# A change to a kernel

A Trainium2 kernel in raw Bass. Each change is traced through the code before it is run; then its result is given, and at the end why.

## The inputs

From the reference program:

~~~python
D_MODEL = 1024
BATCH = 1
SEQ = 1024
DEPTH = 2
DEC_BATCH = 8
DEC_SEQ = 1
PAST_LEN = 2048
PAGE_SIZE = 128
N_MIXERS = 2
N_ATTN_LAYERS = (DEPTH + 1) // 2
N_CONV_LAYERS = DEPTH // 2
N_HEADS = 16
HEAD_DIM = D_MODEL // N_HEADS
CONV_WIDTH = 3
D_FF = -(-8 * D_MODEL // (3 * 256)) * 256
Q_BLOCK = 128
RMS_EPS = 1e-6
FORGET_BIAS_INIT = 3.0
NEG_INF = -1e30
kernel_name = "fox_shortconv_hybrid_step"
_drawn_inputs = setup_inputs
def setup_inputs(seed: int = 0) -> dict:
    key = jax.random.key(seed)
    ks = jax.random.split(key, 24)
    n_pages = PAST_LEN // PAGE_SIZE
    n_used = DEC_BATCH * n_pages
    n_pool = n_used + (n_used + 3) // 4
    f32 = jnp.float32
    nrm = lambda k, shape, scale: jax.random.normal(k, shape, f32) * scale
    page_table = jax.random.permutation(ks[6], n_pool)[:n_used].reshape(DEC_BATCH, n_pages).astype(jnp.int32)
    return {
        "x_prompt": nrm(ks[0], (BATCH, SEQ, D_MODEL), 1.0),
        "x_sample": nrm(ks[1], (DEC_BATCH, DEC_SEQ, D_MODEL), 1.0),
        "cache_k": nrm(ks[2], (N_ATTN_LAYERS, n_pool, PAGE_SIZE, N_HEADS, HEAD_DIM), 1.0),
        "cache_v": nrm(ks[3], (N_ATTN_LAYERS, n_pool, PAGE_SIZE, N_HEADS, HEAD_DIM), 1.0),
        "cache_logf": jax.nn.log_sigmoid(FORGET_BIAS_INIT + nrm(ks[4], (N_ATTN_LAYERS, n_pool, PAGE_SIZE, N_HEADS), 1.0)),
        "state_conv": nrm(ks[5], (N_CONV_LAYERS, DEC_BATCH, CONV_WIDTH - 1, D_MODEL), 1.0),
        "page_table": page_table,
        "norm_mix": 1.0 + nrm(ks[7], (DEPTH, D_MODEL), 0.02),
        "norm_ffn": 1.0 + nrm(ks[8], (DEPTH, D_MODEL), 0.02),
        "w_ffn_in": nrm(ks[9], (DEPTH, D_MODEL, 2 * D_FF), D_MODEL ** -0.5),
        "w_ffn_out": nrm(ks[10], (DEPTH, D_FF, D_MODEL), D_FF ** -0.5),
        "norm_final": 1.0 + nrm(ks[11], (D_MODEL,), 0.02),
        "attn_w_qkvf": nrm(ks[12], (N_ATTN_LAYERS, D_MODEL, 3 * D_MODEL + N_HEADS), D_MODEL ** -0.5),
        "attn_b_f": FORGET_BIAS_INIT + nrm(ks[13], (N_ATTN_LAYERS, N_HEADS), 0.1),
        "attn_w_o": nrm(ks[14], (N_ATTN_LAYERS, D_MODEL, D_MODEL), D_MODEL ** -0.5),
        "conv_w_in": nrm(ks[15], (N_CONV_LAYERS, D_MODEL, 3 * D_MODEL), D_MODEL ** -0.5),
        "conv_kernel": nrm(ks[16], (N_CONV_LAYERS, CONV_WIDTH, D_MODEL), CONV_WIDTH ** -0.5),
        "conv_w_out": nrm(ks[17], (N_CONV_LAYERS, D_MODEL, D_MODEL), D_MODEL ** -0.5),
    }
def setup_inputs(seed=0):
    import zlib
    import numpy as np
    out = dict(_drawn_inputs(seed))
    spreads = {}
    factors = {}
    for name, (base, spread) in spreads.items():
        noise = np.random.default_rng([zlib.crc32(name.encode()), seed]).standard_normal(out[name].shape)
        drawn = base * np.exp(spread * noise) if base else spread * noise
        out[name] = __import__('jax').numpy.asarray(drawn.astype(out[name].dtype))
    for name, factor in factors.items():
        out[name] = (out[name] * factor).astype(out[name].dtype)
    return out
~~~

## The kernel

This version passes the check below. Parts that the changes do not touch are left out, as marked.

~~~python
from contextlib import ExitStack, contextmanager
import concourse.bass as bass
from concourse import mybir
F32 = mybir.dt.float32
F32R = mybir.dt.float32r
BF16 = mybir.dt.bfloat16
I32 = mybir.dt.int32
ALU = mybir.AluOpType
ACT = mybir.ActivationFunctionType
X_AXIS = mybir.AxisListType.X
P = 128
NEG_INF = -1e30
# ... lines 13 to 37 left out
):
    _, S, D = x_prompt.shape
    NSEQ = x_sample.shape[0]
    _, POOL, PAGE, H, DH = cache_k.shape
    NPG = page_table.shape[1]
    DFF = w_ffn_out.shape[1]
    T = S + NSEQ
    KT = D // P
    TT = S // P
    NB = 3
    TB = T // NB
    BANK = 512
    NPAIR = H // 2
    QS = DH ** -0.5
    NPAGES = NSEQ * NPG
    KSLOT, VSLOT = 3, 3
    HID = DFF // P
    CHUNKS = [6, 6, 5, 5]
    UNITS = [(7, 0), (7, 1), (6, 0), (6, 1), (5, 0), (5, 1), (4, 0), (4, 1), (3, 0), (2, 0), (1, 0), (0, 0)]
# ... lines 57 to 69 stand in the diff
    assert DH * 2 == P and NPG == 16 and NPAGES == P and sum(CHUNKS) == HID
    x_tok = x_prompt.rearrange("o (t p) d -> p (o t) d", p=P)
    x_smp = x_sample.rearrange("b o d -> (b o) d")
    k_pages = cache_k.rearrange("l g p h d -> (l g) p (h d)")
    v_pages = cache_v.rearrange("l g p h d -> (l g) p (h d)")
    logf_pages = cache_logf.rearrange("l g p h -> (l g) (p h)")
    w_qkvf = attn_w_qkvf.rearrange("l k n -> (l k) n")
    w_o = attn_w_o.rearrange("l k n -> (l k) n")
    w_cin = conv_w_in.rearrange("l k n -> (l k) n")
    w_cout = conv_w_out.rearrange("l k n -> (l k) n")
    w_in = [w_ffn_in[l, :, :] for l in range(2)]
# ... lines 81 to 89 left out
    with ctx:
# ... lines 91 to 94 left out
        PS = ctx.enter_context(nc.psum_tensor("PS", [P, 8 * BANK], F32))
# ... lines 96 to 112 left out
        ones = sb("ones", [P, P], F32)
# ... lines 114 to 117 left out
        s_bias = sb("s_bias", [P, H, NPAGES], F32, att)
# ... lines 119 to 129 left out
        pages_sb = sb("pages_sb", [1, NPAGES], I32, att)
        with ExitStack() as front:
# ... lines 132 to 141 left out
            lf = sb("lf", [P, PAGE * H], F32, front)
            lc = sb("lc", [P, PAGE * H], F32, front)
# ... lines 144 to 156 left out
            tot = sb("tot", [P, H], F32, front)
            mask_f = sb("mask_f", [P, P], F32, front)
        with ExitStack() as loop:
            vpage = sb("vpage", [P, VSLOT, D], F32, loop)
            kpage = sb("kpage", [P, KSLOT, D], F32, loop)
            q_bc = sb("q_bc", [P, D], F32, loop)
            s_raw = sb("s_raw", [P, NPG, H], F32, loop)
# ... lines 164 to 183 left out
            z = sb("z", [P, NPG + 1, H], F32, loop)
            ps = sb("ps", [P, NPG + 1, H], F32, loop)
# ... lines 186 to 219 left out
        lf_in = sem("lf_in")
# ... lines 221 to 251 left out
        lgt = sem("lgt")
        ncd = sem("ncd")
        q4d = [sem(f"q4d{r}") for r in range(3)]
        b7d = sem("b7d")
# ... lines 256 to 261 left out
        lct = sem("lct")
# ... lines 263 to 297 left out
        kin = [sem(f"kin{n}") for n in range(KSLOT)]
        vin = [sem(f"vin{n}") for n in range(VSLOT)]
# ... lines 300 to 349 left out
        def phase(i, n):
            return (NSLOT * i + n - BASE) // PACE, (NSLOT * i + n - BASE) % PACE
# ... lines 352 to 355 left out
        def _(sp):
# ... lines 357 to 379 left out
            def load_q(n):
                if n > 0:
                    sp.wait_ge(w_lod[w_slot(n - 1)], w_count(n - 1))
                sp.dma_start(raw[0][:, :, :], w_tile(w_qkvf, 0, KT, n % 3 * D + n // 3 * P)).then_inc(w_raw[0], 16)
            def load_p(m):
                if m >= VSLOT:
                    sp.wait_ge(vfr, m - VSLOT + 1)
                sp.dma_start(vpage[:, m % VSLOT, :], w_qkvf[m % KT * P:(m % KT + 1) * P, m // KT * D:(m // KT + 1) * D])\
                  .then_inc(vin[m % VSLOT], 16)
            def page_id(n):
                return sp.value_load(pages_sb[0:1, bass.ds(n, 1)], min_val=0, max_val=POOL - 1)
            def load_k(n):
                if n >= KSLOT:
                    sp.wait_ge(kfr, n - KSLOT + 1)
                src = k_pages[bass.ds(page_id(n), 1), :, :].rearrange("a p n -> p (a n)")
                sp.dma_start(kpage[:, n % KSLOT, :], src).then_inc(kin[n % KSLOT], 16)
            def load_v(n):
                m = NPROJ + n
                sp.wait_ge(vfr, m - VSLOT + 1)
                src = v_pages[bass.ds(page_id(n), 1), :, :].rearrange("a p n -> p (a n)")
                sp.dma_start(vpage[:, m % VSLOT, :], src).then_inc(vin[m % VSLOT], 16)
            def load_query(b):
                if b > 0:
                    sp.wait_ge(kml, NPG * b)
                sp.dma_start(q_bc[:, :], q_spill[b:b + 1, :].to_broadcast([P, D])).then_inc(qbi, 16)
            load_q(0)
            sp.wait_ge(rsm, 1)
            sp.wait_ge(hst, 1)
            load_p(0)
            sp.wait_ge(vec_t, 1)
            load_p(1)
            load_p(2)
            for m in range(VSLOT, KT):
                load_p(m)
# ... lines 414 to 419 stand in the diff
            for g in range(KSLOT):
                load_k(g)
            sp.wait_ge(q4d[0], 1)
            for j in range(4):
                sp.dma_start(q_spill[:, 256 * j:256 * (j + 1)], qkv4[0][32 * j:32 * j + NSEQ, :]).then_inc(qsp, 16)
# ... lines 425 to 441 stand in the diff
                    sp.dma_start(dst[:, 256 * j:256 * (j + 1)], qkv4[r][32 * j:32 * j + NSEQ, :]).then_inc(out0, 16)
            def pair(i):
                for n in range(NSLOT):
                    if n == 1 and i < LAST:
                        load_q(3 * i + 5)
                    if n == 5 and i < LAST - 1:
                        load_q(3 * i + 6)
                    if n == 10 and i < LAST - 1:
                        load_q(3 * i + 7)
                    if i == LAST and n == 0:
                        wl[0].value = w_count(3 * NPAIR - 1) - 1
# ... lines 453 to 460 left out
                    if r == PACE - 1 and 1 <= b + 2 < NSEQ:
                        load_query(b + 2)
                    for g in range(NPAGES - KSLOT):
                        if KEY_AT[g] == slot:
                            load_k(g + KSLOT)
                    for m in range(NPROJ + NPAGES - VSLOT):
                        if VAL_AT[m] == slot:
                            if m + VSLOT < NPROJ:
                                load_p(m + VSLOT)
                            else:
                                load_v(m + VSLOT - NPROJ)
# ... lines 472 to 493 left out
            def ffn_loads(l):
                h0 = 0
                for n in CHUNKS:
                    with counted_loop(sp, 0, n, {wl[0]: 1, wl[1]: 1}) as j:
                        load_w(0, w_tile(w_in[l], 0, KT, j * P + h0 * P))
                        load_w(1, w_tile(w_in[l], 0, KT, j * P + (h0 * P + DFF)))
                    out_loads(w_out[l], h0 * P, n)
                    h0 += n
# ... lines 502 to 517 left out
        def _(gp):
# ... lines 519 to 521 left out
            def then(ins):
                ins.then_inc(po, 1)
                gp.wait_ge(po, steps.up())
            gp.memset(xs4[:, :], 0.0).then_inc(x_z, 1)
            gp.memset(eps[:, :], RMS_EPS)
            then(gp.memset(ones[:, :], 1.0))
            gp.affine_select(out=ident[:, :], in_=ones[:, :], compare_op=ALU.is_equal, fill=0.0, base=0,
                             pattern=[[-1, P]], channel_multiplier=1).then_inc(cst, 1)
            then(gp.memset(mask_f[:, :], 0.0))
            gp.affine_select(out=mask_f[:, :], in_=mask_f[:, :], compare_op=ALU.is_ge, fill=NEG_INF, base=0,
                             pattern=[[-1, P]], channel_multiplier=1).then_inc(cst, 1)
            then(gp.affine_select(out=suffix[:, :], in_=ones[:, :], compare_op=ALU.is_ge, fill=0.0, base=0,
                                  pattern=[[-1, P]], channel_multiplier=1))
            then(gp.affine_select(out=suffix[:, :], in_=suffix[:, :], compare_op=ALU.is_ge, fill=0.0, base=NPG - 1,
                                  pattern=[[NPG, NSEQ], [0, NPG]], channel_multiplier=-1))
            then(gp.affine_select(out=owner[:, :], in_=ones[0:NSEQ, :], compare_op=ALU.is_ge, fill=0.0, base=0,
                                  pattern=[[1, P]], channel_multiplier=-NPG))
            gp.affine_select(out=owner[:, :], in_=owner[:, :], compare_op=ALU.is_ge, fill=0.0, base=NPG - 1,
                             pattern=[[-1, P]], channel_multiplier=NPG).then_inc(cst, 1)
            then(gp.memset(sel_id[:, :], 0.0))
            for q in range(4):
                ins = gp.affine_select(out=sel_id[:, :], in_=sel_id[:, :], compare_op=ALU.not_equal, fill=1.0,
                                       base=-32 * q, pattern=[[-1, H]], channel_multiplier=1)
                if q < 3:
                    then(ins)
# ... lines 547 to 555 left out
            gp.tensor_scalar(negd[:, :], sel_id[:, 0:NSEQ], -1.0, -NEG_INF, ALU.add, ALU.mult).then_inc(mfd, 1)
            then(gp.memset(w_lo[0][:, :, :].bitcast(F32), 0.0))
# ... lines 558 to 560 left out
            gp.indirect_dma_start(out=lf[:, :], out_offset=None, in_=logf_pages,
                                  in_offset=bass.IndirectOffsetOnAxis(ap=page_col[:, 0:1], axis=0)).then_inc(lf_in, 16)
# ... lines 563 to 569 left out
            def add_squares(total, tile, first=False):
# ... lines 571 to 573 left out
                gp.tensor_tensor(total, total, tile, ALU.add).then_inc(sqa, 1)
# ... lines 575 to 582 left out
            def multiply(n):
                gp.wait_ge(kin[n % KSLOT], 16 * (n // KSLOT + 1))
                if n % NPG == 0:
                    gp.wait_ge(qbi, 16 * (n // NPG + 1))
                gp.tensor_tensor(kpage[:, n % KSLOT, :], kpage[:, n % KSLOT, :], q_bc[:, :], ALU.mult).then_inc(kml, 1)
# ... lines 588 to 590 left out
            def v_rows(i):
                gp.wait_ge(tkl, 2 * i + 2)
                gp.wait_ge(ktd, 16 * (i + 1))
                gp.tensor_tensor(tok[:, :, :].rearrange("p t (h d) -> p t h d", d=DH),
                                 v_pack[:, :, :, 0, :].bitcast(F32), v_pack[:, :, :, 1, :].bitcast(F32),
                                 ALU.add).then_inc(vtk, 1)
# ... lines 597 to 600 left out
            def sample_scores(b):
                gp.wait_ge(kfr, NPG * (b + 1))
                if b > 0:
                    gp.wait_ge(sa6, b)
                bias = s_bias[:, :, b * NPG:(b + 1) * NPG].rearrange("p h g -> p g h")
                gp.tensor_tensor(z[:, 0:NPG, :], s_raw[:, :, :], bias, ALU.add).then_inc(zad, 1)
            def multiply_for(slot):
                for n in range(NPAGES):
                    if KEY_AT[n] == slot:
                        multiply(n)
            multiply(0)
            low_q(2)
            multiply(1)
            low_query(0)
            multiply(2)
# ... lines 616 to 621 stand in the diff
                    slot = NSLOT * i + n
                    b, r = phase(i, n)
                    if n == 3:
                        v_rows(i)
                    if n == 1 and i < LAST:
                        low_q(3 * i + 4)
                    if n == 5 and i < LAST:
                        low_q(3 * i + 5)
                    if n == 10 and i < LAST - 1:
                        low_q(3 * i + 6)
                    if n == 13 and i < LAST:
                        low_keys(i + 1)
# ... lines 634 to 644 stand in the diff
                        gp.tensor_tensor(stile[:, :, :], stile[:, :, :],
                                         negd[:, :].unsqueeze(2).to_broadcast([P, NSEQ, H // 4]), ALU.add).then_inc(sn3, 1)
                    multiply_for(slot + 1)
            for i in range(NPAIR):
                pair(i)
            wh[0].value, wh[1].value = w_count(3 * NPAIR - 1), w_count(3 * NPAIR - 2)
            sq.value = sums.value = KT
            low(0)
            low(1)
            z3 = t2[:, 0:T]
            rsc = Count(rs)
            def out_lows(last=False, final=False):
# ... lines 657 to 662 left out
                if final:
                    gp.wait_ge(rs, rsc.up())
                    then(gp.memset(z3, 0.0))
# ... lines 666 to 698 left out
        def _(act):
# ... lines 700 to 703 left out
            def then(ins):
                ins.then_inc(ac, 1)
                act.wait_ge(ac, steps.up())
# ... lines 707 to 713 left out
            then(act.activation(junk[:, :], xs4[:, :], ACT.Square, accum_out=rstd4[:, 0:1]))
# ... lines 715 to 770 left out
            then(act.activation(et[:, :], zt[:, :], ACT.Abs))
# ... lines 772 to 819 left out
            def select(i):
                for h in range(2):
                    r = slice(h * DH, (h + 1) * DH)
                    ins = act.activation(sel[h][r, :], ones[r, :], ACT.Copy, scale=sel_id[r, 2 * i + h:2 * i + h + 1])
# ... lines 824 to 827 left out
            def sample_row(b):
                if b == 0:
                    act.wait_ge(sn4, 1)
                act.activation(z[:, NPG:NPG + 1, :], s_new[:, b:b + 1, :], ACT.Copy).then_inc(zrow, 1)
# ... lines 832 to 871 left out
            act.wait_ge(lgt, 2)
# ... lines 873 to 877 left out
            def sample_new():
                act.wait_ge(sn3, 1)
                for j in range(4):
                    r = slice(32 * j, 32 * (j + 1))
                    ins = act.activation(s_new[r, :, HQ * j:HQ * (j + 1)], stile[r, :, :], ACT.Copy)
                ins.then_inc(sn4, 1)
            def pair(i):
# ... lines 885 to 906 left out
                if i > 0:
                    store_output(i - 1, 0)
                sample(1)
                exponentials(i, 2)
                normalise(i, 7)
                sample(2)
                if not more:
                    high(0)
                exponentials(i, 3)
                total(i, 6)
                sample(3)
# ... lines 918 to 923 stand in the diff
                high_turned(i, 0)
                total(i, 5)
                store_values(i)
                sample(5)
                exponentials(i, 6)
                high_turned(i, 1)
                normalise(i, 5)
                sample(6)
                exponentials(i, 7)
                high_turned(i, 2)
                total(i, 4)
                sample(7)
                exponentials(i, 8)
                high_turned(i, 3)
                normalise(i, 4)
                sample(8)
                exponentials(i, 9)
                output_halves(i, 3)
# ... lines 942 to 949 stand in the diff
                    high(1)
                exponentials(i, 10)
                store_output(i, 3)
                high_turned(i, 5)
                normalise(i, 2)
                sample(10)
                exponentials(i, 11)
                high_turned(i, 6)
                normalise(i, 1)
                sample(11)
                if more:
# ... lines 961 to 1066 left out
        def _(pe):
# ... lines 1068 to 1104 left out
                for t in range(TT):
                    ins = pe.transpose(PS[:, base + t * P:base + (t + 1) * P], xtok[:, t, k * P:(k + 1) * P], ident[:, :])
                ins.then_inc(ftr, 1)
            def gate_step(k):
                pe.wait_ge(alo, k + 1)
                for n, (w, x) in enumerate(((w_hi[0], a_hi), (w_hi[0], a_lo), (w_lo[0], a_hi))):
                    for b in range(2):
                        ins = pe.matmul(bank(6 + b), w[:, k, :], x[:, k, b * BANK:(b + 1) * BANK],
                                        start=k == 0 and n == 0, stop=k == KT - 1 and n == 2)
                if k == KT - 1:
                    ins.then_inc(mm[0], 1)
# ... lines 1116 to 1128 stand in the diff
                                    vpage[:, m % VSLOT, 256 * j:256 * (j + 1)], start=k == 0, stop=k == KT - 1)
                ins.then_inc(vfr, 1)
            turn_x(0)
            turn_x(1)
            pe.wait_ge(wf_in, 16)
            pe.wait_ge(hsd, 1)
            for k in range(KT):
                ins = pe.matmul(PS[0:NSEQ, 0:H], hs[:, k, :], wf[:, k, :], start=k == 0, stop=k == KT - 1)
            pe.wait_ge(vec_d, 1)
# ... lines 1138 to 1146 stand in the diff
                proj_page(m)
            wlo[0].up()
            sq = Count(sqa)
            def sum_squares(total):
                for _ in range(KT):
                    sq.up()
                pe.wait_ge(sqa, sq.value)
                pe.matmul(bank(6), ones[:, :], total[:, 0:BANK], start=True, stop=True)
                pe.matmul(bank(7), ones[:, :], total[:, BANK:S], start=True, stop=True)
                pe.matmul(PS[:, RS_TAIL:RS_TAIL + NSEQ], ones[:, :], total[:, S:T], start=True, stop=True)\
                  .then_inc(rs, 1)
# ... lines 1158 to 1162 left out
            def sample_max(b):
# ... lines 1164 to 1166 left out
                else:
                    pe.wait_ge(q4d[2], 1)
                pe.transpose(PS[0:H, 7 * BANK + S_MAX:7 * BANK + S_MAX + P], zmax[:, :], ident[:, :]).then_inc(sa2, 1)
            def sample_spread(b):
                pe.wait_ge(sa3, b + 1)
                pe.matmul(bank(7, S_SPREAD, S_SPREAD + H), ones[0:H, :], mdiag[:, :], start=True, stop=True)\
                  .then_inc(sa4, 1)
            def sample_sum(b):
                pe.wait_ge(sa7, b + 1)
                for j in range(4):
                    ins = pe.matmul(quadrant(j, S_SUM, S_SUM + 1), psum_s[:, HQ * j:HQ * (j + 1)], ones[:, 0:1],
                                    start=True, stop=True)
                ins.then_inc(sa8, 1)
            def value_page(b, g):
                n = NPROJ + b * NPG + g
                if g == 0:
                    pe.wait_ge(sa6, b + 1)
                pe.wait_ge(vin[n % VSLOT], 16 * (n // VSLOT + 1))
                page_product(g, vpage[:, n % VSLOT, :])
# ... lines 1186 to 1190 left out
            def value_new():
                for j in range(4):
                    pe.matmul(quadrant(j, S_OUT, S_OUT + 256), ps[:, NPG, HQ * j:HQ * (j + 1)],
                              qkv4[2][:, :], start=False, stop=True)
            def sample_turn(b):
                pe.wait_ge(so1, b + 1)
                for c in range(2):
                    ins = pe.transpose(bank(7, S_OUT + c * P, S_OUT + (c + 1) * P), o_rows[:, c * P:(c + 1) * P],
                                       ident[:, :])
                ins.then_inc(so2, 1)
# ... lines 1201 to 1276 left out
            def pair(i):
# ... lines 1278 to 1283 left out
                for n in range(NSLOT):
# ... lines 1285 to 1301 left out
                            fill(1)
                        rest -= 3
                    b, r = phase(i, n)
                    if r == 0 and b > 0:
                        sample_turn(b - 1)
                    if r == 3 and b >= 0:
                        sample_spread(b)
                    if n > TURN:
                        values(i, n - TURN - 1)
                    if n >= TURN:
                        turn_block(i, n - TURN)
# ... lines 1313 to 1319 stand in the diff
                            else:
                                value_page((m - NPROJ) // NPG, (m - NPROJ) % NPG)
                    if r == PACE - 1 and b >= 0:
                        value_new()
                        sample_sum(b)
            def project(n, a, k0=0, k1=KT):
                for k in range(k0, k1):
                    projection(n, a, k)
            def turn_pages(g):
                if g == 0:
                    pe.wait_ge(lcb, 1)
# ... lines 1331 to 1333 left out
                for h in range(4 * g, 4 * g + 4):
                    ins = pe.transpose(bank(4 + g % 2, h % 4 * P, (h % 4 + 1) * P),
                                       lf[:, :].rearrange("p (r h) -> p r h", h=H)[:, :, h], ident[:, :])
                ins.then_inc(lbt, 1)
            project(0, 0, 0, 4)
            pe.wait_ge(gzc, 1)
            for t in range(TT):
                ins = pe.transpose(bank(0, P + t * H, P + (t + 1) * H), gz[:, t * P:(t + 1) * P], ident[0:H, 0:H])
            ins.then_inc(ztt, 1)
            project(0, 0, 4, 8)
            pe.wait_ge(dgd, 1)
            for n in range(2):
                ins = pe.matmul(bank(4 + n), ones[:, :], diag[:, 4 * n:4 * n + 4, :].rearrange("p t c -> p (t c)"),
# ... lines 1347 to 1357 stand in the diff
              .then_inc(lco, 1)
            project(1, 1)
            turn_pages(0)
            turn_pages(1)
            project(2, 0)
# ... lines 1363 to 1368 stand in the diff
            wlo[0].value, wlo[1].value = w_count(3 * NPAIR - 1), w_count(3 * NPAIR - 2)
            bl = Count(blo)
            def out_product(kts, fresh=False):
                open_product(0, fresh)
                product_steps(0, b_hi, b_lo, range(kts - 1), kts, bl)
                open_product(1, fresh)
                product_steps(1, b_hi, b_lo, range(2), kts)
                product_steps(0, b_hi, b_lo, [kts - 1], kts, bl)
                product_steps(1, b_hi, b_lo, range(2, kts), kts)
                with counted_loop(pe, 1, KT // 2, {wlo[0]: 1, wlo[1]: 1, evd[0]: 1, evd[1]: 1}) as i:
                    product(0, b_hi, b_lo, kts)
                    product(1, b_hi, b_lo, kts)
            def next_norm():
# ... lines 1382 to 1389 left out
            def final_product(kts):
# ... lines 1391 to 1415 left out
                for t in range(TT):
                    pe.matmul(bank(3, t, t + 1), t2[:, t * P:(t + 1) * P], ones[:, 0:1], start=True, stop=True)
                pe.matmul(PS[0:NSEQ, 3 * BANK + TT:3 * BANK + TT + 1], t2[:, S:T], ones[:, 0:1], start=True, stop=True)\
# ... lines 1419 to 1450 left out
        def _(dve):
            steps = Count(dv)
            def then(ins):
                ins.then_inc(dv, 1)
                dve.wait_ge(dv, steps.up())
            done = [Count(mm[s]) for s in range(2)]
            ah, rqc, rrc = ctr(ahi, rq, rr)
            def low_normed(m, x, norm):
# ... lines 1459 to 1465 left out
                dve.scalar_tensor_tensor(out=out, in0=x, scalar=g, in1=hi.bitcast(F32), op0=ALU.mult,
# ... lines 1467 to 1472 left out
            def read_out(s, out, scale=1.0):
                dve.wait_ge(mm[s], done[s].up())
                return dve.scalar_tensor_tensor(out=blocks(out), in0=group(s), scalar=scale, in1=blocks(rinv[:, :]),
                                                op0=ALU.mult, op1=ALU.mult)
# ... lines 1477 to 1480 left out
            dve.tensor_copy(ident_b[:, :], ident[:, :])
            dve.tensor_copy(mask_b[:, :], mask_f[:, :])
            dve.memset(bank(1), 1.0).then_inc(b7d, 1)
            dve.wait_ge(hst, 1)
            dve.tensor_copy(xsr[:, :, :].rearrange("p k b -> p (k b)"),
                            PS[:, 7 * BANK:7 * BANK + KT * NSEQ]).then_inc(xsd, 1)
            dve.wait_ge(rsm, 1)
            dve.reciprocal(rstd4[:, 0:1], rstd4[:, 1:2]).then_inc(rs4, 1)
            dve.wait_ge(vec_d, 1)
            dve.wait_ge(xsd, 1)
# ... lines 1491 to 1496 stand in the diff
                    if m >= 3:
                        dve.wait_ge(xsp[m % 3], 16 * (m // 3))
                        dve.wait_ge(alo, m - 2)
                    base = (2 + 2 * (m % 2)) * BANK
                    dve.tensor_copy(xf[m % 3][:, :], PS[:, base:base + S]).then_inc(fev, 1)
                if m > 0:
                    dve.wait_ge(fev, m)
                    dve.wait_ge(ahi, ah.up())
# ... lines 1505 to 1518 stand in the diff
            dve.wait_ge(r8d, 1)
            dve.tensor_tensor(zt[:, 0:TT * H].rearrange("p (t h) -> p t h", h=H),
                              bank(0, P, P + TT * H).rearrange("p (t h) -> p t h", h=H),
                              rstd8[:, :].unsqueeze(2).to_broadcast([P, TT, H]), ALU.mult)
            then(dve.tensor_scalar(zt[0:NSEQ, TT * H:(TT + 1) * H], bank(0, 0, H)[0:NSEQ], rstd4[0:NSEQ, 0:1], None, ALU.mult))
            z3v = zt[:, :].rearrange("p (t h) -> p t h", h=H)
            dve.tensor_tensor(z3v, z3v, bf_bc[:, :].unsqueeze(1).to_broadcast([P, TT + 1, H]), ALU.add).then_inc(zzd, 1)
            dve.wait_ge(rs, 1)
            dve.tensor_copy(rinv[:, 0:S], PS[:, 4 * BANK:6 * BANK]).then_inc(rvd, 1)
            dve.wait_ge(fa, 1)
            dve.tensor_scalar(wt[:, :], et[:, :], 1.0, None, ALU.add).then_inc(wtd, 1)
            def evacuate(n, a):
# ... lines 1531 to 1544 left out
                dve.scalar_tensor_tensor(out=dst[:, x], in0=bank(2 + a), scalar=QS if r == 0 else 1.0, in1=rinv[:, x],
                                         op0=ALU.mult, op1=ALU.mult).then_inc(eva, 1)
            def key_page(n):
                dve.wait_ge(kml, n + 1)
                dve.tensor_reduce(s_raw[:, n % NPG, :], kpage[:, n % KSLOT, :].rearrange("p (h d) -> p h d", d=DH),
                                  X_AXIS, ALU.add).then_inc(kfr, 1)
# ... lines 1551 to 1558 left out
            def sample_shift(b):
                dve.wait_ge(sa4, b + 1)
                dve.tensor_tensor(z[:, :, :], z[:, :, :], bank(7, S_SPREAD, S_SPREAD + H).unsqueeze(1).to_broadcast([P, NPG + 1, H]),
                                  ALU.subtract).then_inc(sa5, 1)
            def sample_sums(b):
                dve.wait_ge(sa6, b + 1)
                dve.tensor_reduce(psum_s[:, :], ps[:, :, :].rearrange("p g h -> p h g"), X_AXIS, ALU.add).then_inc(sa7, 1)
            def sample_scale(b):
                dve.wait_ge(sa8, b + 1)
                then(dve.reciprocal(rl[:, :], bank(7, S_SUM, S_SUM + 1)))
                dve.tensor_scalar(o_rows[:, :], bank(7, S_OUT, S_OUT + 256), rl[:, 0:1], None, ALU.mult).then_inc(so1, 1)
            def sample_output(b):
                dve.wait_ge(so2, b + 1)
                for c in range(2):
                    for e in range(2):
                        r = slice(e * DH, (e + 1) * DH)
                        src = bank(7, S_OUT + c * P, S_OUT + (c + 1) * P).rearrange("p (j n) -> p j n", n=32)
                        dst = o_smp[:, :, b:b + 1].rearrange("p (j c) b -> p j (c b)", c=2)
                        ins = dve.tensor_copy(dst[r, :, c:c + 1], src[r, :, 2 * c + e:2 * c + e + 1])
                ins.then_inc(sa9, 1)
            def maxima(i, n):
# ... lines 1580 to 1586 left out
                if c == 1:
                    then(ins)
# ... lines 1589 to 1600 left out
            def output_sums(i, jj):
# ... lines 1602 to 1605 left out
                for h in range(2):
                    r = slice(h * DH, (h + 1) * DH)
                    dve.tensor_tensor(o_part[j % 2][r, :], bank(6, 256 * h, 256 * (h + 1))[r], o_tmp[r, :], ALU.add)\
# ... lines 1609 to 1620 left out
            dve.wait_ge(fa, 2)
            then(dve.tensor_scalar(wt[:, :], wt[:, :], 1.0, None, ALU.subtract))
            then(dve.tensor_scalar(mt[:, :], wt[:, :], 0.0, None, ALU.is_equal))
            then(dve.tensor_tensor(wt[:, :], wt[:, :], mt[:, :], ALU.add))
            then(dve.reciprocal(wt[:, :], wt[:, :]))
            then(dve.tensor_tensor(wt[:, :], wt[:, :], et[:, :], ALU.mult))
            then(dve.tensor_tensor(wt[:, :], wt[:, :], nt[:, :], ALU.mult))
            then(dve.tensor_tensor(et[:, :], et[:, :], mt[:, :], ALU.mult))
            then(dve.tensor_tensor(wt[:, :], wt[:, :], et[:, :], ALU.add))
            dve.scalar_tensor_tensor(out=lt[:, :], in0=zt[:, :], scalar=0.0, in1=wt[:, :], op0=ALU.min, op1=ALU.subtract)\
               .then_inc(ltd, 1)
# ... lines 1632 to 1650 stand in the diff
            then(dve.tensor_copy(tot[:, :], bank(0, 32, 32 + H)))
            dve.tensor_tensor(lf[:, :].rearrange("p (r h) -> p r h", h=H),
                              tot[:, :].unsqueeze(1).to_broadcast([P, PAGE, H]),
                              lc[:, :].rearrange("p (r h) -> p r h", h=H), ALU.subtract).then_inc(lcb, 1)
            evacuate(1, 1)
            key_page(1)
            for n in range(2):
                dve.wait_ge(lbt, n + 1)
                dve.tensor_copy(s_bias[:, 4 * n:4 * n + 4, :].rearrange("p h g -> p (h g)"), bank(4 + n % 2)).then_inc(lbe, 1)
            key_page(2)
            evacuate(2, 0)
            for n in range(2, 4):
                dve.wait_ge(lbt, n + 1)
# ... lines 1664 to 1669 stand in the diff
                    b, r = phase(i, n)
                    if r == 0 and b > 0:
                        sample_output(b - 1)
                    if 0 <= b < NSEQ:
                        if r == 1:
                            sample_tops(b)
                        if r == 2:
                            sample_maxima(b)
                        if r == 3:
                            sample_shift(b)
                        if r == 4:
                            sample_sums(b)
# ... lines 1682 to 1694 stand in the diff
                    if r == PACE - 1 and b >= 0:
                        sample_scale(b)
                maxima(i, 0)
                keys(0)
                if i > 0:
                    output_sums(i - 1, 0)
                low_values(i)
                scale(0)
                maxima(i, 1)
                keys(1)
                scale(1)
# ... lines 1706 to 1762 left out
                scale(12)
                keys(13)
                low_turned(i, 8)
                scale(13)
                keys(14)
                output_sums(i, 1)
                low_turned(i, 9)
                scale(14)
                if more:
                    evacuate(3 * i + 5, 0)
                if more:
                    evacuate(3 * i + 5, 1)
            for i in range(NPAIR):
                pair(i)
            output_sums(LAST, 0)
            evc = [Count(ev[s]) for s in range(2)]
            done[0].value, done[1].value = w_count(3 * NPAIR - 1), w_count(3 * NPAIR - 2)
            bh = Count(bhi)
            dve.wait_ge(sa9, NSEQ)
            for m in range(KT + 1):
                if m < KT:
                    if m >= 4:
                        dve.wait_ge(blo, m - 3)
                    dve.wait_ge(oin[m % 4], 16 * (m // 4 + 1))
                    dve.tensor_copy((t0, t1, t2, t3)[m % 4][:, S:T], o_smp[:, m, :]).then_inc(oas, 1)
                if m > 0:
                    dve.wait_ge(oas, m)
                    dve.wait_ge(bhi, bh.up())
# ... lines 1791 to 1798 left out
            def final_adds():
                g = NORMS["final"]
                for m in range(KT):
                    s = m % 2
                    dve.wait_ge(mm[s], done[s].up())
                    dve.tensor_tensor(blocks(x_res[:, m, :]), group(s), blocks(x_res[:, m, :]), ALU.add).then_inc(ev[s], 1)
# ... lines 1805 to 1807 left out
                    dve.tensor_scalar((t0, t1)[m % 2][:, :], x_res[:, m, :], vecs[:, m, g:g + 1], None, ALU.mult)\
                       .then_inc(yt, 1)
                dve.tensor_tensor(smp_g[:, :, :], x_res[:, :, S:T], vecs[:, :, g:g + 1].to_broadcast([P, KT, NSEQ]),
                                  ALU.mult).then_inc(ysm, 1)
# ... lines 1812 to 1816 left out
                for t in range(0, TT, 2):
                    dve.tensor_scalar(y_tok[:, t, :], y_tok[:, t, :], r_col[:, t:t + 1], None, ALU.mult).then_inc(yrv, 1)
                dve.tensor_scalar(y_smp[:, :], PS[0:NSEQ, 0:D], r_col[0:NSEQ, TT:TT + 1], None, ALU.mult).then_inc(yrv, 1)
            def out_adds(norm=None):
# ... lines 1821 to 1823 left out
                with counted_loop(dve, 0, KT // 2, per) as i:
                    for s in range(2):
                        x = tile(x_res, 2 * i + s)
                        dve.wait_ge(mm[s], done[s].up())
                        dve.tensor_tensor(blocks(x), group(s), blocks(x), ALU.add).then_inc(ev[s], 1)
# ... lines 1829 to 1835 left out
            def ffn(norm):
                for c, n in enumerate(CHUNKS):
                    with counted_loop(dve, 0, n, {done[0]: 1, done[1]: 1, evc[0]: 1, evc[1]: 1, sl: 1, prc: 1,
# ... lines 1839 to 1845 left out
                        dve.tensor_tensor(t1[:, :], t1[:, :], t0[:, :], ALU.mult).then_inc(prd, 1)
# ... lines 1847 to 1854 left out
            then(dve.memset(t2[:, 0:2], 0.0))
            bh.value = bh.value + HID
            with counted_loop(dve, 0, KT // 2, {done[0]: 3, done[1]: 3, evc[0]: 3, evc[1]: 3, prc: 2, bh: 2, bl: 2,
                                                steps: 2 * 6}) as i:
                for m in range(2):
# ... lines 1860 to 1870 left out
                    then(dve.tensor_tensor(t2[:, 2:T + 2], t2[:, 2:T + 2], t1[:, :], ALU.mult))
                    dve.tensor_copy(conv_rows[:, bass.ds(f, 1), :].rearrange("p a r -> p (a r)"), t2[:, S:T + 2])\
                       .then_inc(cvt, 1)
                    then(dve.tensor_scalar(t3[:, :], t2[:, 2:T + 2], vec(TAP + 2), None, ALU.mult))
                    then(dve.scalar_tensor_tensor(out=t3[:, 0:S], in0=t2[:, 1:S + 1], scalar=vec(TAP + 1),
                                                  in1=t3[:, 0:S], op0=ALU.mult, op1=ALU.add))
                    then(dve.scalar_tensor_tensor(out=t3[:, 0:S], in0=t2[:, 0:S], scalar=vec(TAP),
                                                  in1=t3[:, 0:S], op0=ALU.mult, op1=ALU.add))
                    for j in (1, 0):
                        prev = vec(PREV, 24).rearrange("p (b j) -> p b j", j=2)[:, :, j]
                        then(dve.scalar_tensor_tensor(out=t3[:, S:T], in0=prev, scalar=vec(TAP + j),
                                                      in1=t3[:, S:T], op0=ALU.mult, op1=ALU.add))
                    dve.tensor_tensor(t3[:, :], t3[:, :], t0[:, :], ALU.mult).then_inc(prd, 1)
# ... lines 1884 to 1892 left out
def kernel(**inputs):
# ... lines 1894 to 1905 left out
    lc, _, w1, _ = inputs["state_conv"].shape
    outs = [(b, s, d), (db, ds, d), (la, b, s, h, dh), (la, b, s, h, dh), (la, b, s, h),
            (la, db, ds, h, dh), (la, db, ds, h, dh), (la, db, ds, h), (lc, b, w1, d), (lc, db, w1, d)]
# ... lines 1909 to 1913 left out
~~~

## The check

Each version is built for the chip and then run in the instruction-level simulator with its race detector on. The run must end, and the outputs must be finite and agree with the reference within bounds. A version can fail by a data race, a semaphore race, a deadlock, NaN or inf, wrong values, a read of memory that it has not written, or a refusal by the build. The simulator fills memory that was never written with NaN and refuses most reads of bytes that still belong to an earlier tile.

## Change 1, to the kernel above

~~~diff
--- before.py
+++ after.py
@@ -57,13 +57,14 @@
     BLOCKS = [(3, 0), (3, 1), (3, 2), (3, 3), (2, 0), (2, 1), (2, 2), (1, 0), (1, 1), (0, 0)]
     NSLOT, NUNIT, NBLK, TURN = 15, 12, 10, 5
     FILL = [4, 5, 5, 5, 5, 2, 2, 2, 2, 2, 2, 2, 3, 3, 4]
-    BASE, PACE = 14, 13
-    KEYS = [1, 2, 2, 3, 4, 5, 5, 6, 7, 8, 8, 9, 10, 11, 11, 12]
-    VALS = [4, 5, 5, 6, 6, 7, 7, 8, 8, 9, 9, 10, 10, 11, 11, 12]
-    FRONT_KEYS = 4
-    KEY_AT = [-1] * FRONT_KEYS + list(range(NPG - FRONT_KEYS)) + [BASE + PACE * (b - 1) + g for b in range(1, NSEQ) for g in KEYS]
+    BASE, PACE = 8, 14
+    KEYS = [2, 2, 3, 4, 4, 5, 6, 6, 7, 8, 8, 9, 10, 10, 11, 12]
+    VALS = [4, 5, 5, 6, 7, 7, 8, 8, 9, 9, 10, 11, 11, 12, 12, 13]
+    FRONT_KEYS = 6
+    KEY_AT = [-1] * FRONT_KEYS + [0, 0, 1, 2, 2, 3, 4, 4, 5, 6]
+    KEY_AT += [BASE + PACE * (b - 1) + g for b in range(1, NSEQ) for g in KEYS]
     NPROJ = 3 * KT
-    VAL_AT = [-1] * KT + [0, 0, 1, 2, 2, 3, 4, 4] + [6, 7, 7, 8, 9, 9, 10, 10]
+    VAL_AT = [-1] * (2 * KT) + [0, 1, 2, 3, 4, 5, 6, 7]
     VAL_AT += [BASE + PACE * b + g for b in range(NSEQ) for g in VALS]
     LAST_OF = {3: 3, 2: 6, 1: 8, 0: 9}
     assert TB * NB == T and TB <= BANK and PAGE == P and NPAIR == NSEQ == KT == TT == 8
@@ -414,6 +415,8 @@
             sp.wait_ge(xsd, 1)
             sp.dma_start(x_spill.rearrange("k p t -> p k t")[:, :, S:T], xsr[:, :, :]).then_inc(xss, 16)
             load_q(1)
+            for m in range(KT, KT + VSLOT):
+                load_p(m)
             sp.wait_ge(misc_in, 48)
             sp.wait_ge(ftr, KT)
             sp.wait_ge(sqr, 8)
@@ -425,17 +428,21 @@
             sp.wait_ge(qsp, 64)
             load_query(0)
             load_q(2)
+            for m in range(KT + VSLOT, KT + VSLOT + 4):
+                load_p(m)
+            load_k(3)
+            load_q(3)
+            for m in range(KT + VSLOT + 4, 2 * KT + VSLOT):
+                load_p(m)
+            for g in range(KSLOT + 1, KSLOT + 3):
+                load_k(g)
             sp.wait_ge(ltd, 1)
             sp.dma_start(logf_prompt.rearrange("l o (t p) h -> p (l o t) h", p=P),
                          lt[:, 0:TT * H].rearrange("p (t h) -> p t h", h=H)).then_inc(out0, 16)
             sp.dma_start(logf_sample.rearrange("l b o h -> (l b o) h"), lt[0:NSEQ, TT * H:(TT + 1) * H]).then_inc(out0, 16)
-            for m in range(KT, KT + VSLOT):
-                load_p(m)
-            load_k(3)
-            load_q(3)
-            for g in range(KSLOT + 1, KSLOT + FRONT_KEYS):
+            load_q(4)
+            for g in range(KSLOT + 3, KSLOT + FRONT_KEYS):
                 load_k(g)
-            load_q(4)
             def store_sample(r, dst):
                 sp.wait_ge(q4d[r], 1)
                 for j in range(4):
@@ -616,6 +623,8 @@
             multiply(3)
             low_keys(0)
             low_q(3)
+            multiply(4)
+            multiply(5)
             multiply_for(0)
             def pair(i):
                 for n in range(NSLOT):
@@ -634,11 +643,11 @@
                         low_query(i + 1)
                     if r == 0 and 0 <= b < NSEQ:
                         sample_scores(b)
-                    if i == 0 and n == 6:
+                    if i == 0 and n == 1:
                         gp.wait_ge(q4d[0], 1)
                         gp.wait_ge(q4d[1], 1)
                         gp.tensor_tensor(o_rows[:, :], qkv4[0][:, :], qkv4[1][:, :], ALU.mult).then_inc(sn1, 1)
-                    if i == 0 and n == 8:
+                    if i == 0 and n == 3:
                         gp.wait_ge(sn2, 1)
                         then(gp.tensor_tensor(stile[:, :, :], snew4[:, :].unsqueeze(1).to_broadcast([P, NSEQ, H // 4]),
                                               sel_id[:, 0:NSEQ].unsqueeze(2).to_broadcast([P, NSEQ, H // 4]), ALU.mult))
@@ -918,6 +927,8 @@
                 exponentials(i, 4)
                 normalise(i, 6)
                 sample(4)
+                if i == 0:
+                    sample_new()
                 if more:
                     high_q(3 * i + 5)
                 exponentials(i, 5)
@@ -942,8 +953,6 @@
                 high_turned(i, 4)
                 normalise(i, 3)
                 sample(9)
-                if i == 0:
-                    sample_new()
                 if i < LAST - 1:
                     high_q(3 * i + 6)
                 if not more:
@@ -1116,13 +1125,13 @@
             def quadrant(j, a, b, n=7):
                 return PS[32 * j:32 * j + HQ, n * BANK + a:n * BANK + b]
             def proj_page(m):
-                n, k = (1 if m < KT else 7), m % KT
+                n, k = (1 if m < 2 * KT else 7), m % KT
                 if m == 0:
                     pe.wait_ge(hsd, 1)
                 if m == KT:
+                    pe.wait_ge(q4d[0], 1)
+                if m == 2 * KT:
                     pe.wait_ge(b7d, 2)
-                if m == 2 * KT:
-                    pe.wait_ge(q4d[1], 1)
                 pe.wait_ge(vin[m % VSLOT], 16 * (m // VSLOT + 1))
                 for j in range(4):
                     ins = pe.matmul(PS[32 * j:32 * j + NSEQ, n * BANK:n * BANK + 256], hs[:, k, :],
@@ -1138,9 +1147,9 @@
             pe.wait_ge(w_lod[0], 1)
             pe.wait_ge(b7d, 1)
             for k in range(KT):
-                gate_step(k)
                 if k + 2 < KT:
                     turn_x(k + 2)
+                gate_step(k)
                 if k >= 3:
                     proj_page(k - 3)
             for m in range(5, KT):
@@ -1313,7 +1322,7 @@
                     fill(rest)
                     if r == 1 and 0 <= b < NSEQ:
                         sample_max(b)
-                    for m in range(KT, NPROJ + NPAGES):
+                    for m in range(2 * KT, NPROJ + NPAGES):
                         if VAL_AT[m] == NSLOT * i + n:
                             if m < NPROJ:
                                 proj_page(m)
@@ -1347,11 +1356,15 @@
                                 start=True, stop=True)
             ins.then_inc(rs, 1)
             project(0, 1)
+            for m in range(KT, KT + 4):
+                proj_page(m)
             pe.wait_ge(ltd, 1)
             for t in range(TT):
                 ins = pe.transpose(PS[0:H, 6 * BANK + t * P:6 * BANK + (t + 1) * P], lt[:, t * H:(t + 1) * H], ident[:, :])
             ins.then_inc(lgt, 1)
             project(1, 0)
+            for m in range(KT + 4, 2 * KT):
+                proj_page(m)
             pe.wait_ge(lct, 1)
             pe.matmul(bank(0, 32, 32 + H), suffix[:, :], tot[:, :], start=True, stop=False)
             pe.matmul(bank(0, 32, 32 + H), owner[:, :], lt[0:NSEQ, TT * H:(TT + 1) * H], start=False, stop=True)\
@@ -1363,6 +1376,7 @@
             turn_pages(2)
             turn_pages(3)
             project(2, 1)
+            pe.wait_ge(q4d[1], 1)
             for i in range(NPAIR):
                 pair(i)
             values(LAST, NBLK - 1)
@@ -1491,6 +1505,13 @@
             dve.tensor_tensor(hs[:, :, :], xsr[:, :, :],
                               vecs[:, :, NORMS["mix0"]:NORMS["mix0"] + 1].to_broadcast([P, KT, NSEQ]), ALU.mult).then_inc(hsd, 1)
             g = NORMS["mix0"]
+            lf3 = lf[:, :].rearrange("p (r h) -> p h r", h=H)
+            lc3 = lc[:, :].rearrange("p (r h) -> p h r", h=H)
+            def gate_sums(h0, h1):
+                dve.wait_ge(lf_in, 16)
+                for h in range(h0, h1):
+                    ins = dve.tensor_tensor_scan(lc3[:, h, :], ones[:, 0:PAGE], lf3[:, h, :], 0.0, ALU.mult, ALU.add)
+                return ins
             for m in range(KT + 1):
                 if m < KT:
                     dve.wait_ge(ftr, m + 1)
@@ -1505,14 +1526,18 @@
                     dve.scalar_tensor_tensor(out=a_lo[:, m - 1, 0:S], in0=xf[(m - 1) % 3][:, :], scalar=vecs[:, m - 1, g:g + 1],
                                              in1=a_hi[:, m - 1, 0:S].bitcast(F32), op0=ALU.mult, op1=ALU.subtract)\
                        .then_inc(alo, 1)
+                if 5 <= m < KT:
+                    gate_sums(2 * m - 10, 2 * m - 8)
             def project_sample(r):
                 dve.wait_ge(vfr, KT * (r + 1))
                 dve.wait_ge(rs4, 1)
-                n = 1 if r == 0 else 7
+                n = 1 if r < 2 else 7
                 dve.tensor_scalar(qkv4[r][:, :], bank(n, 0, 256), rstd4[:, 0:1], QS if r == 0 else 1.0, ALU.mult, ALU.mult)\
                    .then_inc(q4d[r], 1)
             dve.wait_ge(ssd, 1)
             dve.reciprocal(rstd8[:, :], rstd8[:, :]).then_inc(r8d, 1)
+            then(gate_sums(6, H))
+            dve.tensor_copy(tot[:, :], lc[:, (PAGE - 1) * H:PAGE * H]).then_inc(lct, 1)
             project_sample(0)
             dve.wait_ge(ztt, 1)
             dve.wait_ge(misc_in, 48)
@@ -1632,19 +1657,13 @@
             evacuate(0, 1)
             dve.wait_ge(lgt, 1)
             dve.tensor_tensor_scan(cum[:, :], gone[:, :], PS[0:H, 6 * BANK:8 * BANK], 0.0, ALU.mult, ALU.add).then_inc(lgt, 1)
-            dve.wait_ge(lf_in, 16)
-            lf3 = lf[:, :].rearrange("p (r h) -> p h r", h=H)
-            lc3 = lc[:, :].rearrange("p (r h) -> p h r", h=H)
-            for h in range(H):
-                ins = dve.tensor_tensor_scan(lc3[:, h, :], ones[:, 0:PAGE], lf3[:, h, :], 0.0, ALU.mult, ALU.add)
-            then(ins)
-            dve.tensor_copy(tot[:, :], lc[:, (PAGE - 1) * H:PAGE * H]).then_inc(lct, 1)
             dve.memset(bank(7), 1.0).then_inc(b7d, 1)
             dve.wait_ge(ncd, 2)
             for q in range(2):
                 dve.scalar_tensor_tensor(out=negcum[32 + 64 * q:32 + 64 * q + H, :], in0=cum[:, :], scalar=-1.0,
                                          in1=negcum[0:H, :].bitcast(F32), op0=ALU.mult, op1=ALU.subtract).then_inc(ncd, 1)
             evacuate(1, 0)
+            project_sample(1)
             key_page(0)
             dve.wait_ge(lco, 1)
             dve.wait_ge(lct, 1)
@@ -1664,6 +1683,8 @@
                 dve.tensor_copy(s_bias[:, 4 * n:4 * n + 4, :].rearrange("p h g -> p (h g)"), bank(4 + n % 2)).then_inc(lbe, 1)
             key_page(3)
             evacuate(2, 1)
+            key_page(4)
+            key_page(5)
             def pair(i):
                 more = i < LAST
                 def keys(n):
@@ -1682,13 +1703,11 @@
                     for g in range(NPAGES):
                         if KEY_AT[g] == NSLOT * i + n:
                             key_page(g)
-                    if i == 0 and n == 5:
-                        project_sample(1)
-                    if i == 0 and n == 7:
+                    if i == 0 and n == 2:
                         dve.wait_ge(sn1, 1)
                         dve.tensor_reduce(snew4[:, :], o_rows[:, :].rearrange("p (h d) -> p h d", d=DH), X_AXIS, ALU.add)\
                            .then_inc(sn2, 1)
-                    if i == 0 and n == 12:
+                    if i == 0 and n == 9:
                         project_sample(2)
                 def scale(n):
                     b, r = phase(i, n)
~~~

### Trace

1. Hunks in order.
 - Schedule: `BASE, PACE = 8, 14`, new `KEYS`, `VALS`, `KEY_AT`, `VAL_AT`, `FRONT_KEYS = 6`.
 - SP: `load_p(8..10)` after `load_q(1)`; `load_p(11..14)`, `load_k(3)`, `load_q(3)`, `load_p(15..18)`, `load_k(4)`, `load_k(5)` after `load_q(2)`; then the logf stores, `load_q(4)` and `load_k(6..8)`. Semaphores `vfr`, `kfr`, `vin`, `kin`.
 - Pool: `multiply(4)`, `multiply(5)` in front; the `sn1` and `sn3` work moves to slots 1 and 3.
 - ACT: `sample_new()` moves up, from after `sample(9)` to after `sample(4)`.
 - PE: pages 8..15 go to bank 1, with a wait on `q4d[0]` added and those on `b7d` and `q4d[1]` moved; `turn_x(k + 2)` precedes `gate_step(k)`; pages 8..15 are computed before the pairs.
 - DVE: the gate scans are split over the front (`lf`, `lc`, `tot`); `project_sample(1)` moves before `key_page(0)`; `key_page(4)`, `key_page(5)` are added; the `sn1` reduce and `project_sample(2)` move to slots 2 and 9.

2. Lengths of the tables. `KEY_AT` has 6 + 10 = 16 entries for sequence 0, then 7 * 16, making 128 = `NPAGES`. `VAL_AT` has 16 + 8 = 24 = `NPROJ`, then 8 * 16. Both agree with their index ranges.

3. Front pages, first trips. SP issues `load_p(0..7)` as before. `load_p(8)` waits `vfr` >= 6, `load_p(10)` waits `vfr` >= 8. PE supplies these with `proj_page(0..7)`: pages 0..4 run inside the k loop, pages 5..7 follow it. Before this SP has issued `load_q(1)`, whose wait on `w_lod` concerns block 0. No new dependence of pages 0..7 on pages 8..10 appears. This part closes.

4. Is bank 1 safe for page 8? `proj_page(8)` now carries `if m == KT: pe.wait_ge(q4d[0], 1)`, and `q4d[0]` is incremented by the DVE instruction that reads bank 1 for r = 0. The overwrite is therefore ordered after the read. For r = 1, `n = 1 if r < 2 else 7` reads bank 1 after `vfr` >= 16, matching `n, k = (1 if m < 2 * KT else 7)`. Page 16 goes to bank 7 under `b7d` >= 2. This closes for the printed accesses.

5. `turn_x(k + 2)` before `gate_step(k)`. DVE trip m waits `ftr` >= m + 1; `a_lo` for k is produced on trip k + 1 and needs `ftr` k + 2. Those turns were issued one iteration earlier. The opening wait of `turn_x` is left out; a wait on evacuation of k would be met by DVE trip k, which needs nothing later from PE. No cycle is seen.

6. Gate scans. `gate_sums(2 * m - 10, 2 * m - 8)` on m = 5, 6, 7 covers heads 0..5, and `then(gate_sums(6, H))` the rest. All 16 heads are covered once. `dve.wait_ge(lf_in, 16)` precedes the reads, and the `tot` copy follows a semaphore wait on the last scan. The Trainium skill's VectorE page warns that same-engine read-after-write needs a semaphore; one is there, and that queue is strict FIFO. Closed.

7. Middle trips of SP against DVE. Can `load_k(3)` be issued where it now stands? The order on SP is:
 `for m in range(KT + VSLOT, KT + VSLOT + 4): load_p(m)` (m = 11..14), then `load_k(3)`, `load_q(3)`, then `for m in range(KT + VSLOT + 4, 2 * KT + VSLOT): load_p(m)` (m = 15..18).
 `load_p(14)` waits `vfr` >= 12, met by `proj_page(11)`, one of the four pages after `project(0, 1)`. So SP can reach `load_k(3)`.
 `load_k(3)` has n >= `KSLOT`, so `sp.wait_ge(kfr, n - KSLOT + 1)` is `kfr` >= 1. The printed increment of `kfr` is in `key_page`: `.then_inc(kfr, 1)`. The first call is `key_page(0)` on DVE.

8. What stands before `key_page(0)` on DVE? The new order is `evacuate(1, 0)`, `project_sample(1)`, `key_page(0)`. `project_sample(1)` opens with `dve.wait_ge(vfr, KT * (r + 1))`, which is `vfr` >= 16. `vfr` counts one per `proj_page`, so 16 requires pages 0..15 all done.

9. Can `proj_page(15)` run? It waits `pe.wait_ge(vin[m % VSLOT], 16 * (m // VSLOT + 1))`: slot 0, value 16 * 6 = 96. The loads of slot 0 are m = 0, 3, 6, 9, 12, 15. The first five give 80. The sixth is `load_p(15)`, issued only after SP passes `load_k(3)`. In the printed code no other queue issues these page loads.

10. Ring: SP at `load_k(3)` waits `kfr` >= 1; `kfr` needs DVE to pass `project_sample(1)`; DVE waits `vfr` >= 16; PE stops in `proj_page(15)` at `vin[0]` = 80 against 96; the missing 16 come from SP's later `load_p(15)`. At that point `vfr` is at most 15. Nothing inside the ring has slack. Could a value page raise `vfr`? Value loads start at page 24, later on SP and PE than this stop. Before the change, `key_page(0)` preceded `project_sample(1)`, which was at slot 5 of pair 0, so the same wait was open. The finding is a certain hang in the front.

11. Pool moves. `multiply(4)` waits for `load_k(4)`, whose `kfr` >= 2 is behind the ring. The `sn1` product at slot 1 waits `q4d[1]`, also behind it. These add no earlier failure.

12. The last trips. `phase` gives (15i + n - 8) // 14; the last slot is 119, so 111 // 14 = 7 and r = 13. Formerly slot 118 gave 104 = 8 * 13, b = 8, r = 0, which issued `sample_turn(7)` and `sample_output(7)`. Now b = 8 would first occur at slot 120, which does not exist. After the pairs PE has `values(LAST, NBLK - 1)` and DVE has `output_sums(LAST, 0)`, with no printed turn or output for sequence 7. `sa9` is raised by `sample_output`, for b = 0..6, reaching 7, while `dve.wait_ge(sa9, NSEQ)` wants 8. That is a second hang, met much later and also never satisfied by the printed lines.

13. Ranking. The front ring of step 10 comes first and holds on every schedule, since it consists of in-order queue waits only. The tail of step 12 would stop the kernel even without it. No race was found in the front before the ring; the waits on bank 1 and `lc` are in place. The forecast is a deadlock, with SP at `load_k(3)`, DVE at `project_sample(1)` and PE at `proj_page(15)`.

Verdict before the run: it deadlocks (chance of passing: 2 in 100).

### Result

The version failed with a data race.

~~~text
RaceCondition: Single-core race (core 0)
WRITE(PS) without proper synchronization with prior op READ(PS) which is DVE instruction #59, but this WRITE is only synchronized with DVE instructions through #57.
Prior Instruction I-18588 : DVE TensorScalarPtr wait:S[lgt]>=1 out=[dt.float32@cum_set:[[1024, 16], [1, 1024]]] in=[dt.float32@gone_set:[[1024, 16], [1, 1024]], 0, dt.float32@PS_set+3072:[[4096, 16], [1, 1024]]] op0=AluOpType.mult reverse0=False op1=AluOpType.add reverse1=False apply_transpose=False is_tensor_scalar_addr=False is_scalar_tensor_tensor=True is_tensor_tensor_scan=True negate_second_output=False  update:S[lgt]++1
Current Instruction I-18589 : DVE Memset out=[dt.float32@PS_set+3584:[[4096, 128], [1, 512]]] mode=Const constant=1065353216  update:S[b7d]++1
~~~

## Trying a fix

The message names a write to PS without synchronisation. I-18588 is the DVE scan that fills `cum` from PS columns 3072 to 4095, banks 6 and 7. I-18589 is `dve.memset(bank(7), 1.0)`, which starts at column 3584, so it overwrites the scan's second half. The read is DVE #59; the memset is ordered only through #57. The change moved the gate scans away from between these lines, and their `then(ins)` was the wait that covered the scan. A repair needs a wait on the scan's completion: PE raises `lgt` to 1 and the scan to 2, so `lgt` >= 2 directly names the reader. The stops of steps 10 and 12 also hold, so page loads 15 to 18 go before `load_k(3)`, and sequence 7 gets its turn and output.

~~~diff
--- before.py
+++ after.py
@@ -431,8 +431,8 @@
             for m in range(KT + VSLOT, KT + VSLOT + 4):
                 load_p(m)
+            for m in range(KT + VSLOT + 4, 2 * KT + VSLOT):
+                load_p(m)
             load_k(3)
             load_q(3)
-            for m in range(KT + VSLOT + 4, 2 * KT + VSLOT):
-                load_p(m)
             for g in range(KSLOT + 1, KSLOT + 3):
                 load_k(g)
@@ -1380,4 +1380,5 @@
             for i in range(NPAIR):
                 pair(i)
+            sample_turn(NSEQ - 1)
             values(LAST, NBLK - 1)
             wlo[0].value, wlo[1].value = w_count(3 * NPAIR - 1), w_count(3 * NPAIR - 2)
@@ -1658,4 +1659,5 @@
             dve.wait_ge(lgt, 1)
             dve.tensor_tensor_scan(cum[:, :], gone[:, :], PS[0:H, 6 * BANK:8 * BANK], 0.0, ALU.mult, ALU.add).then_inc(lgt, 1)
+            dve.wait_ge(lgt, 2)
             dve.memset(bank(7), 1.0).then_inc(b7d, 1)
             dve.wait_ge(ncd, 2)
@@ -1794,4 +1796,5 @@
             for i in range(NPAIR):
                 pair(i)
+            sample_output(NSEQ - 1)
             output_sums(LAST, 0)
             evc = [Count(ev[s]) for s in range(2)]
~~~

The memset now follows the scan's own increment. `load_p(15)` needs only `vfr` >= 13, so PE reaches 16, `project_sample(1)` passes and `key_page(0)` frees `load_k(3)`. After the pairs `so1` reaches 8, the turn raises `so2` to 8 and the output raises `sa9` to 8. The remaining risk is in left-out lines: memory shared between the front and loop tensors, and ACT's slot conditions under the new pace. Chance of passing: 70 in 100.

The patched version passed the check.

The run confirms that the four hunks together pass; the patched version was not run on a chip. The patch cures the reported fault: the memset now waits on the scan's own increment. The reordered page loads and the added turn and output were not tested singly, so the two stops rest on the code. The patch gives up the early issue of `load_k(3)` and `load_q(3)`, now behind `load_p(18)` and its wait for `vfr` >= 16.

## Why change 1 failed

A later VectorE write over bytes that an earlier VectorE instruction reads needs an order after that read, by a wait or an explicit drain, even on the one engine; the message reports that this synchronization is missing. Before the change, `then(ins)` after the sixteen gate scans supplied that order through `dv`.

Harm on a chip is unclear. The VectorE page says the DRAIN is no data-visibility fence and that an instruction which is not held starts earlier. Its measured cases are reads after writes, not a write after a read.

The trace in hindsight. Step 6's own statements hold, but it was incomplete. It checked the gate scans where they arrived and never visited the place they left, where the `cum` scan and the memset became neighbours. Step 1 did not list the removed `then(ins)` or its `dv` wait. Step 13's "No race was found in the front before the ring" rested on that gap. Its claim that the ring comes first was false, and so the forecast named the wrong failure.

The ring of steps 7 to 10 recounts correctly. It lies after the memset in DVE order, so it is not met first. The patched version removes it by issuing `load_p` through page 18 before `load_k(3)`.

Step 12's missing last sequence also stands on the printed code. The patched version adds `sample_turn(NSEQ - 1)` and `sample_output(NSEQ - 1)`. No run showed either stop.

To carry over. When a block that ends in a semaphore wait is moved, check the instructions before its old place against those after it for overlapping bytes, wherever no other wait orders them. The wait may have ordered an earlier access before a later one, a read before a write on the same engine included.
